# A change to a kernel

A Trainium2 kernel in raw Bass. Each change is traced through the code before it is run; then its result is given, and at the end why.

## The inputs

From the reference program:

~~~python
D_MODEL = 1024
BATCH = 1
SEQ = 1024
DEPTH = 1
DEC_BATCH = 8
DEC_SEQ = 8
PAST_LEN = 8192
PAGE_SIZE = 128
EPS = 1e-6
CONV_W = 4
LRU_WIDTH = D_MODEL
LRU_BLOCKS = 16
LRU_BLOCK = LRU_WIDTH // LRU_BLOCKS
LRU_C = 8.0
GLA_HEADS = 4
GLA_DK = D_MODEL // (2 * GLA_HEADS)
GLA_DV = D_MODEL // GLA_HEADS
GLA_RANK = 16
GLA_TAU = 16.0
GLA_CHUNK = 64
SSD_HEADS = 16
SSD_HEADDIM = D_MODEL // SSD_HEADS
SSD_WIDTH = SSD_HEADS * SSD_HEADDIM
SSD_GROUPS = 2
SSD_STATE = 64
SSD_CHUNK = 64
SSD_CONV_CH = SSD_WIDTH + 2 * SSD_GROUPS * SSD_STATE
MEM_TOKENS = 256
XA_HEADS = 4
XA_HD = D_MODEL // XA_HEADS
D_FF = 256 * (-(-(8 * D_MODEL) // (3 * 256)))
N_BRANCH = 3
IN_SIZES = (LRU_WIDTH, LRU_WIDTH,
            GLA_HEADS * GLA_DK, GLA_HEADS * GLA_DK, GLA_HEADS * GLA_DV, GLA_HEADS * GLA_DV, GLA_RANK,
            SSD_WIDTH, SSD_CONV_CH, SSD_HEADS,
            N_BRANCH * D_MODEL)
N_IN = sum(IN_SIZES)
kernel_name = 'hybrid_lru_gla_ssd_decoder_step'
~~~

The reference program's inputs, by name, type and shape:

~~~text
x_prompt: float32 [1, 1024, 1024]
x_sample: float32 [8, 8, 1024]
mem_prompt: float32 [1, 256, 1024]
state_lru_h: float32 [1, 8, 1024]
state_lru_conv: float32 [1, 8, 3, 1024]
state_gla_S: float32 [1, 8, 4, 128, 256]
state_ssd_h: float32 [1, 8, 16, 64, 64]
state_ssd_conv: float32 [1, 8, 3, 1280]
cache_mem_k: float32 [1, 8, 256, 4, 256]
cache_mem_v: float32 [1, 8, 256, 4, 256]
norm_mix: float32 [1, 1024]
w_in: float32 [1, 1024, 10528]
lru_conv_w: float32 [1, 4, 1024]
lru_conv_b: float32 [1, 1024]
lru_wa: float32 [1, 16, 64, 64]
lru_ba: float32 [1, 1024]
lru_wx: float32 [1, 16, 64, 64]
lru_bx: float32 [1, 1024]
lru_lambda: float32 [1, 1024]
w_lru_out: float32 [1, 1024, 1024]
gla_w_alpha: float32 [1, 16, 512]
gla_b_alpha: float32 [1, 512]
gla_norm: float32 [1, 256]
w_gla_out: float32 [1, 1024, 1024]
ssd_conv_w: float32 [1, 4, 1280]
ssd_conv_b: float32 [1, 1280]
ssd_dt_bias: float32 [1, 16]
ssd_a_log: float32 [1, 16]
ssd_d: float32 [1, 16]
ssd_norm: float32 [1, 1024]
w_ssd_out: float32 [1, 1024, 1024]
w_mix_out: float32 [1, 1024, 1024]
norm_xattn: float32 [1, 1024]
norm_mem: float32 [1, 1024]
w_xq: float32 [1, 1024, 1024]
w_xk: float32 [1, 1024, 1024]
w_xv: float32 [1, 1024, 1024]
w_xo: float32 [1, 1024, 1024]
norm_ffn: float32 [1, 1024]
w_ffn_gate: float32 [1, 1024, 2816]
w_ffn_up: float32 [1, 1024, 2816]
w_ffn_down: float32 [1, 2816, 1024]
norm_final: float32 [1024]
~~~

## The kernel

This version passes the check below. Parts that the changes do not touch are left out, as marked.

~~~python
from contextlib import ExitStack
import concourse.bass as bass
from concourse import mybir
F32 = mybir.dt.float32
F32R = mybir.dt.float32r
ALU = mybir.AluOpType
ACT = mybir.ActivationFunctionType
AX_X = mybir.AxisListType.X
P = 128
D = 1024
DT = D // P
LP = 1024
NB = 8
LS = 8
TS = NB * LS
T = LP + TS
TT = LP // P
# ... lines 18 to 106 left out
        jobs.extend([f"xp{c}"] + ([f"xs{c + 1}"] if c + 1 < TT else []) + [f"xv{c}"])
    jobs.extend([f"xs{TT}", f"xp{TT}", f"xv{TT}", "xw"])
    for t in range(DT):
        use([("xo", t * P)], f"xo{t}")
    jobs.append("fn")
    for c in range(FC + 1):
        for i in range(2 if c < FC else 0):
            use([("fg", (2 * c + i) * P)], f"fg{c}_{i}")
            use([("fu", (2 * c + i) * P)], f"fu{c}_{i}")
        for i in range(2 if c else 0):
            use([("fd", (c - 1, i))], *(f"fd{c - 1}_{t}" for t in range(4 * i, 4 * i + 4)))
    jobs.extend(f"yt{c}" for c in range(TT + 1))
    return w, jobs
WLIST, JOBS = plan()
JOB = {name: n for n, name in enumerate(JOBS)}
FIRST_W = {}
for _n, _tile in enumerate(WLIST):
    FIRST_W.setdefault(_tile[:2], _n)
NW_AT = {0: 0, 1: 32, 2: 74, 3: 108, 4: 148}
def build(nc, ins, outs, stop=99):
    I, O = ins, outs
    ctx = ExitStack()
    with ctx:
        def sb(name, shape, dt=F32):
            return ctx.enter_context(nc.sbuf_tensor(name, shape, dt))
        def sem(name):
            return ctx.enter_context(nc.semaphore(name))
        base = -(-nc.sbuf_base // 32) * 32
        arena = sb("arena", [P, (4 * DT * T) + SLOTS * DT * P + 8])
        def at(name, shape, dt, offset):
            return nc.alloc_sbuf_tensor_at(name, shape, dt, offset=base + offset)
        HALF = 4 * DT * T
        Hh = at("Hh", [P, DT, T], F32R, 0)
        Hl = at("Hl", [P, DT, T], F32R, HALF)
        Yh = at("Yh", [P, DT, T], F32R, 2 * HALF)
        Yl = at("Yl", [P, DT, T], F32R, 3 * HALF)
        YA = at("YA", [P, 2 * DT, T], F32, 2 * HALF)
        X = at("X", [P, DT, T], F32, 2 * HALF)
        XT = at("XT", [P, 2, TT + 1, P], F32, 3 * HALF + 24 * D)
        MNh = at("MNh", [P, DT, M], F32R, 3 * HALF)
        MNl = at("MNl", [P, DT, M], F32R, 3 * HALF + 4 * DT * M)
        KM = at("KM", [P, 2, D], F32, 3 * HALF + 8 * DT * M)
        Q = at("Q", [P, DT, T], F32, 3 * HALF)
        Fh = at("Fh", [P, 2, 2, T], F32R, 3 * HALF)
        Fl = at("Fl", [P, 2, 2, T], F32R, 3 * HALF + 16 * T)
        Wh = sb("Wh", [P, SLOTS, DT, P], F32R)
        Wr = at("Wr", [P, SLOTS, DT, P], F32, 4 * HALF)
        Wl = at("Wl", [P, SLOTS, DT, P], F32R, 4 * HALF)
        WK = sb("WK", [P, 8 * WT])
        ident = sb("ident", [P, P])
        ones = sb("ones", [P, P])
        m_le = sb("m_le", [P, P])
        m_gt = sb("m_gt", [P, P])
        m_ch = sb("m_ch", [P, P])
        s_le = sb("s_le", [TS, TS])
        s_gt = sb("s_gt", [TS, TS])
        seqcol = sb("seqcol", [TS, NB])
        seqm = sb("seqm", [P, NB, TS], mybir.dt.bfloat16)
        YT = sb("YT", [P, T // 2])
        rmask = YT[:].bitcast(mybir.dt.bfloat16)
        PV = sb("PV", [P, DT, NROW])
        PQ = sb("PQ", [P, CT, QROW])
        SC = sb("SC", [P, DT, 3])
        CB = sb("CB", [P, DT, 36])
        CQ = sb("CQ", [P, CT, 27])
        NSC = sb("NSC", [P, DT])
        LAM = sb("LAM", [P, 4, DT])
        EPSC = sb("EPSC", [P, 1])
        ST = sb("ST", [P, 48])
        def wk(i, n=WT, off=0):
            return WK[:, i * WT + off:i * WT + off + n]
        PS = ctx.enter_context(nc.psum_tensor("PS", [P, 2, 3, 512], F32))
        PM = ctx.enter_context(nc.psum_tensor("PM", [P, 2, 512], F32))
        DTK = wk(7, 288).rearrange("p (s c h) -> p s c h", s=2, c=TT + 1)
        H_ssd = wk(7, 512, 288)
        CBM = wk(7, 256, 800)
        DBC = wk(7, SH, 1056)
        DTB, ALOG = wk(7, SH, 1072), wk(7, SH, 1088)
        DAB = wk(6, 128, D)
        CZ = wk(6, 512).rearrange("p (b t) -> p b t", b=NB)
        YI = [wk(7, 512, 288), wk(0, 512)]
        Yhf = at("Yhf", [P, DT, T], F32, 2 * HALF)
        Ylf = at("Ylf", [P, DT, T], F32, 3 * HALF)
        def MI(k):
            return wk((6, 7, 2)[k % 3] if k < DT - 2 else 4 + k % 2)[:, 0:T]
        def EC(c):
            return wk(4, 32, D + 48 * (c % 2))
        def WJ(c):
            return wk(4, 16, D + 48 * (c % 2) + 32)
        def EL(c):
            return wk(4, 16, D + 96 + 16 * (c % 2)) if c < TT else wk(3, 128, D)
        def YZ(q):
            return wk(4, 512, q % 2 * 512)[0:P if q < 2 * TT else TS]
        def RM(q):
            c, g = divmod(q, 2)
            n = P if c < TT else TS
            if g == 0:
                return Ylf[0:n, :, c * P:c * P + n]
            return wk(6)[0:n, 0:8 * n].rearrange("p (h i) -> p h i", h=8)
        def pairs(ap):
            return ap.rearrange("p (k a d) -> p k a d", k=4, a=2)
        def XDT(q):
            c, g = divmod(q, 2)
            if g == 0 and c < TT:
                return Yhf[:, 0:4, c * P:(c + 1) * P].rearrange("p k (a d) -> p k a d", a=2)
            if g == 0:
                return Yhf[0:TS, :, LP:T].rearrange("p (k a) d -> p k a d", a=2)
            return pairs(wk(5, 512)) if c < TT else pairs(wk(1, 512)[0:TS])
        def XW(q):
            c, g = divmod(q, 2)
            if g == 0:
                return Yhf[:, 4:8, c * P:(c + 1) * P]
            return wk(5, 512, 512).rearrange("p (k w) -> p k w", k=4)
        VF = wk(7, D).rearrange("p (k m) -> p k m", k=4)
        MV = WK[:, 2 * WT:2 * WT + 2 * D].rearrange("p (m f) -> p m f", m=2)
        KT_m = WK[:, 0:DT * M].rearrange("p (k m) -> p k m", k=DT)
        KVb = [WK[:, i * 2 * WT:i * 2 * WT + 2 * D].rearrange("p (m f) -> p m f", m=2) for i in range(2)]
        KTb = WK[:, 4 * WT:4 * WT + DT * M].rearrange("p (k m) -> p k m", k=DT)
        PZb = WK[:, 4 * WT:4 * WT + 2 * DT * 120].rearrange("p (a k t) -> p a k t", a=2, k=DT)
        QZb = WK[:, 6 * WT:6 * WT + 2 * DT * 120].rearrange("p (a k t) -> p a k t", a=2, k=DT)
        def Pr(c):
            return wk(4 + c % 2 if c < TT else 6, D)
        def PrT(c):
            return wk(6 + c % 2 if c < TT else 7, D).rearrange("p (k t) -> p k t", k=DT)
        merged = nc.dram_tensor("merged", (3, DT, P, T), F32, kind="Internal").ap()
        dt_scr = nc.dram_tensor("dt_scr", (SH, T), F32, kind="Internal").ap()
        x_scr = nc.dram_tensor("x_scr", ((TT + 1) * P, D), F32, kind="Internal").ap()
        z_scr = nc.dram_tensor("z_scr", ((TT + 1) * P, D), F32, kind="Internal").ap()
        ps_ready = [sem("ps_ready0"), sem("ps_ready1")]
        ps_free = [sem("ps_free0"), sem("ps_free1")]
        w_loaded = [sem(f"w_loaded{i}") for i in range(SLOTS)]
        w_split = sem("w_split")
        w_hi = sem("w_hi")
        masks = sem("masks")
        act_chain = sem("act_chain")
        dve_chain = sem("dve_chain")
        packs = sem("packs")
        packs_zero = sem("packs_zero")
        stored = sem("stored")
        pack_cols = sem("pack_cols")
        NMASK = 25
        NPACK = 18
        NW = NW_AT[stop] if stop in NW_AT else len(WLIST)
        def ready(eng, name):
            n = JOB[name]
            eng.wait_ge(ps_ready[n % 2], n // 2 + 1)
        def read(eng, name):
            n = JOB[name]
            eng.wait_ge(ps_free[n % 2], n // 2 + 1)
        def free_set(eng, name):
            n = JOB[name]
            if n >= 2:
                eng.wait_ge(ps_free[n % 2], n // 2)
        def branch_done(eng, b):
            if b == 0:
                eng.wait_ge(S("y_lo"), DT)
            elif b == 1:
                eng.wait_ge(S("gy_lo"), GH)
            else:
                eng.wait_ge(S("sy_lo"), 2 * (TT + 1))
        def sum_stored(eng, b, t):
            eng.wait_ge(S(f"m_put{t % 2}"), 16 * (b * DT // 2 + t // 2 + 1))
        def pset(name):
            return PS[:, JOB[name] % 2]
        def done(ins, name):
            ins.then_inc(ps_ready[JOB[name] % 2], 1)
# ... lines 273 to 276 left out
        def S(name):
            if name not in sems:
                sems[name] = sem(name)
            return sems[name]
# ... lines 281 to 306 left out
            def link(ins):
                chain[0] += 1
                ins.then_inc(masks, 1)
                pool.wait_ge(masks, chain[0])
# ... lines 311 to 385 left out
        def _(pe):
# ... lines 387 to 431 left out
            for c in range(TT + 1):
                n = P if c < TT else TS
                pe.wait_ge(S("x_scaled"), c + 1)
# ... lines 435 to 735 left out
            def spread(i, name):
                pe.wait_ge(S("nrm_rs"), i + 1)
                free_set(pe, name)
                for c in range(TT + 1):
                    n = P if c < TT else TS
                    mm = pe.matmul(pset(name)[:, c // 3, c % 3 * P:c % 3 * P + n],
                                   ST[0:n, c:c + 1].broadcast_to([n, P]), ident[0:n, 0:n], start=True, stop=True)
# ... lines 743 to 921 left out
                    mm = turn(pset(name)[0:n, k // 4, k % 4 * P:(k % 4 + 1) * P], X[:, k, c * P:c * P + n], P)
                done(mm, name)
        @block.scalar
        def _(act):
            chain = [0]
            def link(ins):
                chain[0] += 1
                ins.then_inc(act_chain, 1)
                act.wait_ge(act_chain, chain[0])
            def sync_chain():
                act.wait_ge(act_chain, chain[0])
            def all_groups(name, dst, func, bias=0.0, scale=1.0):
                ready(act, name)
                for g, (t0, n) in enumerate(GROUPS):
                    ins = act.activation(dst[:, t0:t0 + n], pset(name)[:, g, 0:n], func, bias=bias, scale=scale)
                freed(ins, name)
                read(act, name)
            def store(dst, src):
                n_stores[0] += 1
                act.dma_start(dst, src).then_inc(stored, 16)
            def out_jobs(b):
                def put(t):
                    act.wait_ge(S(f"m_new{b}"), t + 1)
                    act.dma_start(merged[b, t], wk(4 + t % 2)[:, 0:T]).then_inc(S(f"m_put{t % 2}"), 16)
                for t in range(DT):
                    if b > 0:
                        if t >= 2:
                            act.wait_ge(S(f"m_new{b}"), t - 1)
                        else:
                            branch_done(act, b)
                        sum_stored(act, b - 1, t)
                        act.dma_start(wk(2 + t % 2)[:, 0:T], merged[b - 1, t]).then_inc(S(f"m_get{t % 2}"), 16)
                    if t >= 2:
                        read(act, f"ob{b}_{t - 2}")
                    else:
                        branch_done(act, b)
                    all_groups(f"og{b}_{t}", wk(t % 2), ACT.Tanh, scale=0.5)
                    if t and (b < 2 or t <= DT - 2):
                        put(t - 1)
                if b < 2:
                    put(DT - 1)
                    return
                def get(k):
                    sum_stored(act, 2, k)
                    act.dma_start(MI(k), merged[2, k]).then_inc(S(f"mi_in{k % 3}"), 16)
                for k in range(3):
                    if k == 2:
                        act.wait_ge(S("m_new2"), DT - 1)
                    get(k)
                for k in range(DT):
                    if k < DT - 2:
                        act.wait_ge(S(f"mi_in{k % 3}"), 16 * (k // 3 + 1))
                    else:
                        act.wait_ge(S("m_new2"), k + 1)
                    act.activation(Hh[:, k], MI(k), ACT.Copy).then_inc(S("mi_hi"), 1)
                    if k + 3 < DT - 2:
                        act.wait_ge(S("mi_lo"), k + 1)
                        get(k + 3)
            act.wait_ge(packs_zero, 2)
            for row, name, n in ((R_CW, "lru_conv_w", CW), (R_CB, "lru_conv_b", 1), (R_BA, "lru_ba", 1),
                                 (R_BX, "lru_bx", 1), (R_LAM, "lru_lambda", 1), (R_NMIX, "norm_mix", 1),
                                 (R_NX, "norm_xattn", 1), (R_NFFN, "norm_ffn", 1), (R_NMEM, "norm_mem", 1),
                                 (R_NSSD, "ssd_norm", 1)):
                src = I[name][0] if n > 1 else I[name]
                act.dma_start(wk(0)[row:row + n, 0:D], src).then_inc(packs, 16)
            act.dma_start(wk(0)[R_NFIN:R_NFIN + 1, 0:D], I["norm_final"].unsqueeze(0)).then_inc(packs, 16)
            act.dma_start(wk(0)[R_CONV:R_CONV + NB * HIST, 0:D],
                          I["state_lru_conv"][0].rearrange("b k f -> (b k) f")).then_inc(packs, 16)
            act.dma_start(wk(0)[R_H0:R_H0 + NB, 0:D], I["state_lru_h"][0]).then_inc(packs, 16)
            act.dma_start(wk(0)[R_GLA:R_GLA + 1, 0:GH * DK], I["gla_b_alpha"]).then_inc(packs, 16)
            act.dma_start(wk(0)[R_GLA:R_GLA + 1, GH * DK:GH * DK + DV], I["gla_norm"]).then_inc(packs, 16)
            pq = WK[:, WT:WT + SCC]
            act.dma_start(pq[Q_CONV:Q_CONV + NB * HIST],
                          I["state_ssd_conv"][0].rearrange("b k f -> (b k) f")).then_inc(packs, 16)
            act.dma_start(pq[Q_CW:Q_CW + CW], I["ssd_conv_w"][0]).then_inc(packs, 16)
            act.dma_start(pq[Q_CB:Q_CB + 1], I["ssd_conv_b"]).then_inc(packs, 16)
            for i, name in enumerate(("lru_wa", "lru_wx")):
                blocks = I[name][0].rearrange("(t two) i j -> two i t j", two=2)
                for h in range(2):
                    act.dma_start(YA[64 * h:64 * h + 64, DT:2 * DT, i * P + 64 * h:i * P + 64 * h + 64],
# ... lines 1002 to 1033 stand in the diff
            act.activation(LAM[:, 1], PV[:, :, R_LAM], ACT.Relu, scale=-1.0)
            link(act.activation(LAM[:, 0], PV[:, :, R_LAM], ACT.Abs))
            act.activation(LAM[:, 0], LAM[:, 0], ACT.Exp, scale=-1.0).then_inc(S("lam_exp"), 1)
            xin = WK[:, 0:HIST + LP + NB * (HIST + LS)]
            xin_p = xin[:, 0:HIST + LP]
            xin_s = xin[:, HIST + LP:].rearrange("p (b c) -> p b c", b=NB)
            for t in range(DT):
                name = f"lx{t}"
                ready(act, name)
                if t:
                    act.wait_ge(S("conv"), t)
                else:
                    act.wait_ge(S("h_lo"), TT + 1)
                for g, (t0, n) in enumerate(GROUPS):
                    np_ = min(n, LP - t0)
                    ins = act.activation(xin_p[:, HIST + t0:HIST + t0 + np_], pset(name)[:, g, 0:np_], ACT.Copy)
                ins = act.activation(xin_s[:, :, HIST:], pset(name)[:, 2, LP - 768:T - 768]
                                     .rearrange("p (b l) -> p b l", b=NB), ACT.Copy)
                freed(ins, name)
                if t:
                    act.wait_ge(S("y_lo"), t)
                all_groups(f"lg{t}", wk(5), ACT.Copy)
                act.activation(wk(6)[:, 0:T], wk(5)[:, 0:T], ACT.Square).then_inc(S("g_sq"), 1)
                if t == 0:
                    act.wait_ge(S("sc"), 1)
                all_groups(f"lr{t}", wk(2), ACT.Tanh, bias=SC[:, t, 1:2], scale=0.5)
                link(act.activation(wk(3)[:, 0:T], wk(2)[:, 0:T], ACT.Tanh, bias=SC[:, t, 0:1], scale=SC[:, t, 0:1]))
                act.activation(wk(2)[:, 0:T], wk(2)[:, 0:T], ACT.Exp, bias=NSC[:, t:t + 1],
                               scale=NSC[:, t:t + 1]).then_inc(S("a"), 1)
                all_groups(f"li{t}", wk(4), ACT.Tanh, bias=SC[:, t, 2:3], scale=0.5)
                act.wait_ge(S("g_inner"), t + 1)
                act.activation(wk(6)[:, 0:T], wk(6)[:, 0:T], ACT.Tanh, scale=GELU_C).then_inc(S("g_tanh"), 1)
                act.wait_ge(S("u_var"), t + 1)
                act.activation(wk(3)[:, 0:T], wk(3)[:, 0:T], ACT.Sqrt, scale=0.25).then_inc(S("u_mult"), 1)
                act.wait_ge(S("y"), t + 1)
                act.activation(Yh[:, t], wk(5)[:, 0:T], ACT.Copy).then_inc(S("y_hi"), 1)
            ready(act, "lt")
            branch_done(act, 0)
            freed(act.activation(wk(2)[0:36, 0:D], pset("lt")[0:36, 0:2].rearrange("p a c -> p (a c)"), ACT.Copy), "lt")
            read(act, "lt")
            store(O["p_lru_conv"][0, 0], wk(2)[0:3, 0:D])
            store(O["s_lru_conv"][0].rearrange("b k f -> (b k) f"), wk(2)[3:27, 0:D])
            store(O["p_lru_h"][0:1, 0, :], wk(2)[27:28, 0:D])
            store(O["s_lru_h"][0], wk(2)[28:36, 0:D])
            out_jobs(0)
            if stop < 2:
                return
            for t in range(DT - 2, DT):
                sum_stored(act, 0, t)
            act.wait_ge(S("m_new0"), DT)
            V = WK[:, 6 * WT:8 * WT].rearrange("p (c v) -> p c v", c=TT + 1)
            KEt = wk(1).rearrange("p (c d) -> p c d", c=TT + 1)
            RS = [wk(2)[:, 0:T], wk(5)[:, 0:T]]
            def load_alpha(h):
                if h >= 2:
                    ready(act, f"ga{h - 2}")
                act.dma_start(CB[0:16].rearrange("p k c -> p (k c)")[:, h % 2 * P:h % 2 * P + P],
                              I["gla_w_alpha"][0, :, h * P:(h + 1) * P]).then_inc(S(f"wal{h % 2}"), 16)
            load_alpha(0)
            load_alpha(1)
            ready(act, "low")
            for g, (t0, n) in enumerate(GROUPS):
                ins = act.activation(wk(0)[0:16, t0:t0 + n], pset("low")[0:16, g, 0:n], ACT.Copy)
            freed(ins, "low")
            ready(act, "dt")
            for g, (t0, n) in enumerate(GROUPS):
                ins = act.activation(wk(1)[0:16, t0:t0 + n], pset("dt")[0:16, g, 0:n], ACT.Copy)
            freed(ins, "dt")
            read(act, "dt")
            act.dma_start(dt_scr, wk(1)[0:16, 0:T]).then_inc(S("dt_put"), 16)
            act.wait_ge(S("dt_put"), 16)
            for h in range(GH):
                A = [YA[:, i] for i in (2 * h, 2 * h + 1, DT + 2 * h, DT + 2 * h + 1)]
                on = lambda c: A[1][:, 256 + c % 2 * DV:256 + (c % 2 + 1) * DV]
                St = lambda c: A[2][:, c % 2 * DV:(c % 2 + 1) * DV]
                Sb = lambda b: A[3][:, b % 2 * DV:(b % 2 + 1) * DV]
                So = lambda b: A[3][:, 512 + b % 2 * DV:512 + (b % 2 + 1) * DV]
                name = f"ga{h}"
                ready(act, name)
                act.wait_ge(S("nb"), 1)
# ... lines 1114 to 1151 left out
                for c in range(TT + 1):
# ... lines 1153 to 1167 left out
                    st = ST[0:n, 24 + q % 2:25 + q % 2]
                    link(act.activation(on(c)[0:n], pset(name)[0:n, 0, 0:DV], ACT.Square, accum_out=st))
# ... lines 1170 to 1300 left out
            def roots_y(q):
                n = P if q < 2 * TT else TS
                act.wait_ge(S("y_gated"), q + 1)
                st = ST[0:n, 28 + q % 2:29 + q % 2]
                link(act.activation(YT[0:n, 0:512], YZ(q), ACT.Square, scale=0.5, accum_out=st))
# ... lines 1306 to 1389 left out
            def square(i, k):
                if k >= 2:
                    act.wait_ge(S("nrm_mm"), i * DT + k - 1)
                act.activation(wk(4 + k % 2)[:, 0:T], X[:, k], ACT.Square).then_inc(S("nrm_sq"), 1)
            def roots(i):
                act.wait_ge(S("nrm_mm"), (i + 1) * DT)
                act.activation(ST[:, 0:TT], PM[:, 0, 0:TT], ACT.Sqrt, bias=EPSC[:], scale=1.0 / D)
                act.activation(ST[0:TS, TT:TT + 1], PM[0:TS, 0, TT:TT + 1], ACT.Sqrt, bias=EPSC[0:TS], scale=1.0 / D)\
# ... lines 1398 to 1407 left out
            for t in range(DT):
# ... lines 1409 to 1412 left out
                if t == 1:
                    act.wait_ge(S("mem_in"), 16)
                    for i in range(2):
                        link(act.activation(wk(i)[:, 0:D], MV[:, i], ACT.Square, accum_out=ST[:, 30 + i:31 + i]))
                    act.activation(ST[:, 30:32], ST[:, 30:32], ACT.Sqrt, bias=EPSC[:], scale=1.0 / D)\
# ... lines 1418 to 1459 left out
            def probs(c):
# ... lines 1461 to 1465 left out
                for h in range(XH):
                    ins = act.activation(Pr(c)[0:n, h * M:(h + 1) * M], pset(name)[0:n, h // 2, h % 2 * M:(h % 2 + 1) * M],
                                         ACT.Exp, bias=ST[0:n, 32 + 4 * (c % 2) + h:33 + 4 * (c % 2) + h],
                                         scale=XD ** -0.5,
                                         accum_out=ST[0:n, 40 + 4 * (c % 2) + h:41 + 4 * (c % 2) + h])
# ... lines 1471 to 1537 left out
                    if q >= 4:
                        ready(act, f"fd{c - 2}_{DT - 1}")
                    act.activation(Fh[:, c % 2, i], wk(q % 4)[:, 0:T], ACT.Copy).then_inc(S("f_hi"), 1)
            for t in range(DT):
                read(act, f"fd{FC - 1}_{t}")
                square(2, t)
            roots(2)
            act.wait_ge(S("nrm_rs"), 3)
            for c in range(TT + 1):
                n = P if c < TT else TS
                name = f"yt{c}"
                ready(act, name)
                if c >= 2:
                    act.wait_ge(S(f"out{c % 2}"), 16 * (c // 2))
                freed(act.activation(wk(c % 2)[0:n, 0:D], pset(name)[0:n, 0:2].rearrange("p a c -> p (a c)"), ACT.Copy,
                                     scale=ST[0:n, c:c + 1]), name)
                read(act, name)
                y = O["y_prompt"][0, c * P:c * P + n] if c < TT else O["y_sample"].rearrange("b l f -> (b l) f")
                act.dma_start(y, wk(c % 2)[0:n, 0:D]).then_inc(S(f"out{c % 2}"), 16)
            act.wait_ge(S("out0"), 16 * 5)
            act.wait_ge(S("out1"), 16 * 4)
            act.wait_ge(stored, 16 * n_stores[0])
        @block.vector
        def _(dve):
            chain = [0]
            def link(ins):
                chain[0] += 1
                ins.then_inc(dve_chain, 1)
                dve.wait_ge(dve_chain, chain[0])
            def stt(out, in0, scalar, in1, op0, op1):
                return dve.scalar_tensor_tensor(out=out, in0=in0, scalar=scalar, in1=in1, op0=op0, op1=op1)
            MUL, ADD, SUB = ALU.mult, ALU.add, ALU.subtract
            def lo_sum(k):
                dve.wait_ge(S("mi_hi"), k + 1)
                dve.tensor_tensor(Hl[:, k], MI(k), Hh[:, k].bitcast(F32), SUB).then_inc(S("mi_lo"), 1)
            def out_jobs(b):
                for t in range(DT):
                    if b == 2 and t == DT - 1:
                        for k in range(DT - 2):
                            lo_sum(k)
                    th = wk(t % 2)
                    read(dve, f"og{b}_{t}")
                    ready(dve, f"ob{b}_{t}")
                    for g, (t0, n) in enumerate(GROUPS):
                        ins = stt(th[:, t0:t0 + n], th[:, t0:t0 + n], 1.0, pset(f"ob{b}_{t}")[:, g, 0:n], ADD, MUL)
                    freed(ins, f"ob{b}_{t}")
                    read(dve, f"ob{b}_{t}")
                    if t >= 2:
                        sum_stored(dve, b, t - 2)
                    if b == 0:
                        dve.tensor_scalar(wk(4 + t % 2)[:, 0:T], th[:, 0:T], 0.5, None, MUL).then_inc(S(f"m_new{b}"), 1)
                    else:
                        dve.wait_ge(S(f"m_get{t % 2}"), 16 * ((b - 1) * DT // 2 + t // 2 + 1))
                        stt(wk(4 + t % 2)[:, 0:T], th[:, 0:T], 0.5, wk(2 + t % 2)[:, 0:T], MUL, ADD)\
                            .then_inc(S(f"m_new{b}"), 1)
            def conv(xin_p, xin_s, dst, taps, bias, hist, tail):
                link(dve.tensor_copy(xin_s[:, :, 0:HIST], hist))
                for out, src in ((dst[:, 0:LP], lambda k: xin_p[:, k:k + LP]),
                                 (seqs(dst), lambda k: xin_s[:, :, k:k + LS])):
                    link(dve.tensor_scalar(out, src(0), taps[0], bias, MUL, ADD))
                    for k in range(1, CW):
                        link(stt(out, src(k), taps[k], out, MUL, ADD))
                link(dve.tensor_copy(tail[:, 0:HIST], xin_p[:, LP:LP + HIST]))
                return dve.tensor_copy(tail[:, HIST:HIST + NB * HIST].rearrange("p (b k) -> p b k", b=NB),
                                       xin_s[:, :, LS:LS + HIST])
            dve.memset(EPSC[:], EPS).then_inc(S("eps"), 1)
            dve.memset(wk(0)[0:NROW, 0:D], 0.0).then_inc(packs_zero, 1)
            dve.memset(YA[:, DT:2 * DT, 0:2 * P], 0.0).then_inc(packs_zero, 1)
            ready(dve, "pk0")
            freed(dve.tensor_copy(PV[:], pset("pk0")[:, 0, 0:DT * NROW].rearrange("p (k r) -> p k r", k=DT)), "pk0")
            ready(dve, "pk1")
            freed(dve.tensor_copy(PQ[:], pset("pk1")[:, 0, 0:CT * QROW].rearrange("p (k r) -> p k r", k=CT)), "pk1")
            read(dve, "pk0")
            read(dve, "pk1")
            def lo_x(c):
                n = P if c < TT else TS
                dve.wait_ge(S("h_hi"), c + 1)
                dve.tensor_tensor(Hl[:, :, c * P:c * P + n], wk(7)[:, 0:DT * n].rearrange("p (k t) -> p k t", k=DT),
                                  Hh[:, :, c * P:c * P + n].bitcast(F32), SUB).then_inc(S("h_lo"), 1)
            def scale_x(c):
# ... lines 1618 to 1624 stand in the diff
                n = P if c < TT else TS
                if c + 1 <= TT:
                    scale_x(c + 1)
                if c:
                    lo_x(c - 1)
                    dve.wait_ge(S("h_lo"), c)
                ready(dve, f"xt{c}")
                for i in range(2):
                    ins = dve.tensor_tensor(
                        wk(7)[:, i * 4 * n:(i + 1) * 4 * n].rearrange("p (k t) -> p k t", k=4),
                        pset(f"xt{c}")[:, i].rearrange("p (k t) -> p k t", k=4)[:, :, 0:n],
                        PV[:, 4 * i:4 * i + 4, R_NMIX:R_NMIX + 1].broadcast_to([P, 4, n]), MUL)
                    if i == 0:
                        link(ins)
                freed(ins, f"xt{c}")
                read(dve, f"xt{c}")
            lo_x(TT)
            if stop < 1:
                return
            def atanh_of(e, s, s2, p):
                link(dve.tensor_scalar(s, e, 2.0, None, ADD))
                link(dve.reciprocal(s, s))
                link(dve.tensor_tensor(s, s, e, MUL))
                link(dve.tensor_tensor(s2, s, s, MUL))
                link(dve.tensor_scalar(p, s2, 1.0 / 15, None, MUL))
                for m in (13, 11, 9, 7, 5, 3):
                    link(stt(p, p, 1.0 / m, s2, ADD, MUL))
                link(stt(s, p, 1.0, s, ADD, MUL))
            dve.wait_ge(S("lam_exp"), 1)
            atanh_of(LAM[:, 0], LAM[:, 2], LAM[:, 3], NSC[:])
            link(stt(NSC[:], LAM[:, 2], 2.0, LAM[:, 1], MUL, ADD))
            link(dve.tensor_scalar(SC[:, :, 0], NSC[:], 4.0, None, MUL))
            link(dve.tensor_scalar(NSC[:], NSC[:], -4.0, None, MUL))
            dve.tensor_scalar(SC[:, :, 1:3], PV[:, :, R_BA:R_BX + 1], 0.5, None, MUL).then_inc(S("sc"), 1)
            xin = WK[:, 0:HIST + LP + NB * (HIST + LS)]
            xin_p = xin[:, 0:HIST + LP]
            xin_s = xin[:, HIST + LP:].rearrange("p (b c) -> p b c", b=NB)
            link(dve.memset(xin_p[:, 0:HIST], 0.0))
            xc, A, TZ, TI, G, GP, U = (wk(i)[:, 0:T] for i in range(1, 8))
            for t in range(DT):
                read(dve, f"lx{t}")
                conv(xin_p, xin_s, xc, [PV[:, t, R_CW + k:R_CW + k + 1] for k in range(CW)],
                     PV[:, t, R_CB:R_CB + 1], PV[:, t, R_CONV:R_CONV + NB * HIST].rearrange("p (b k) -> p b k", b=NB),
                     CB[:, t]).then_inc(S("conv"), 1)
                dve.wait_ge(S("g_sq"), t + 1)
                link(dve.tensor_scalar(GP, GP, 0.044715, 1.0, MUL, ADD))
                dve.tensor_tensor(GP, GP, G, MUL).then_inc(S("g_inner"), 1)
                dve.wait_ge(S("a"), t + 1)
                link(dve.tensor_tensor(U, A, A, MUL))
                stt(TZ, U, 1.0, TZ, ADD, MUL).then_inc(S("u_var"), 1)
                read(dve, f"li{t}")
                link(stt(TI, TI, 1.0, xc, ADD, MUL))
                dve.wait_ge(S("u_mult"), t + 1)
                link(dve.tensor_tensor(TI, TI, TZ, MUL))
                h0 = PV[:, t, R_H0:R_H0 + NB]
                link(dve.tensor_tensor(LAM[:, 0], seqs(A)[:, :, 0], h0, MUL))
                link(dve.tensor_tensor(seqs(TI)[:, :, 0], seqs(TI)[:, :, 0], LAM[:, 0], ADD))
                link(dve.memset(seqs(A)[:, :, 0:1], 0.0))
                link(dve.tensor_tensor_scan(U, A, TI, 0.0, MUL, ADD))
                dve.tensor_copy(CB[:, t, 27:28], U[:, LP - 1:LP])
                dve.tensor_copy(CB[:, t, 28:36], seqs(U)[:, :, LS - 1]).then_inc(S("cb"), 1)
                dve.wait_ge(S("g_tanh"), t + 1)
                link(stt(GP, GP, 1.0, G, ADD, MUL))
                stt(G, GP, 0.5, U, MUL, MUL).then_inc(S("y"), 1)
                dve.wait_ge(S("y"), t + 1)
                dve.wait_ge(S("y_hi"), t + 1)
                ins = dve.tensor_tensor(Yl[:, t], G, Yh[:, t].bitcast(F32), SUB)
                ins.then_inc(S("y_lo"), 1)
            out_jobs(0)
            if stop < 2:
                return
            V = WK[:, 6 * WT:8 * WT].rearrange("p (c v) -> p c v", c=TT + 1)
            KEt = wk(1).rearrange("p (c d) -> p c d", c=TT + 1)
            QT, KT = wk(3)[:, 0:T], wk(4)[:, 0:T]
            RS = [wk(2)[:, 0:T], wk(5)[:, 0:T]]
            RS2 = WK[:, 2 * WT:8 * WT].rearrange("p (a w) -> p a w", a=2)
            dve.tensor_scalar(LAM[:, 3, 0:GH], PV[:, 0:GH, R_GLA], -1.0, None, MUL).then_inc(S("nb"), 1)
            def chunks(ap, size):
                return ap.rearrange("p (a c) -> p a c", c=size)
            for h in range(GH):
# ... lines 1705 to 1722 left out
                dve.tensor_copy(ST[:, 0:16], chunks(A[2][:, 0:LP], GCH)[:, :, GCH - 1])
                link(dve.tensor_copy(ST[:, 16:24], seqs(A[2])[:, :, LS - 1]))
# ... lines 1725 to 1759 left out
                def update(e, part, b=None):
# ... lines 1761 to 1763 left out
                    stt(new, old, ST[:, i:i + 1], part, MUL, ADD)\
                        .then_inc(S("s_upd"), 1)
                    dve.wait_ge(S("s_upd"), e + 1)
                for c in range(TT + 1):
# ... lines 1768 to 1786 left out
                    st = ST[0:n, 24 + q % 2:25 + q % 2]
# ... lines 1788 to 1903 left out
            def scale_y(q):
                n = P if q < 2 * TT else TS
                dve.wait_ge(S("y_std"), q + 1)
                sc = ST[0:n, 28 + q % 2:29 + q % 2]
# ... lines 1908 to 1976 left out
            def inverses(i):
                dve.wait_ge(S("nrm_std"), i + 1)
                dve.reciprocal(ST[:, 0:TT], ST[:, 0:TT])
                dve.reciprocal(ST[0:TS, TT:TT + 1], ST[0:TS, TT:TT + 1]).then_inc(S("nrm_rs"), 1)
            dve.wait_ge(S("mem_std"), 1)
            link(dve.reciprocal(ST[:, 30:32], ST[:, 30:32]))
            for i in range(2):
                dve.tensor_scalar(MV[:, i], MV[:, i], ST[:, 30 + i:31 + i], None, MUL).then_inc(S("mem_scaled"), 1)
# ... lines 1985 to 2009 left out
            def maxima(c):
# ... lines 2011 to 2015 left out
                mx = ST[0:n, 32 + 4 * (c % 2):36 + 4 * (c % 2)]
# ... lines 2017 to 2019 left out
            def probs(c):
                n = P if c < TT else TS
                read(dve, f"xs{c}")
                sums = ST[0:n, 40 + 4 * (c % 2):44 + 4 * (c % 2)]
# ... lines 2024 to 2130 left out
~~~

## The check

Each version is built for the chip and then run in the instruction-level simulator with its race detector on. The run must end, and the outputs must be finite and agree with the reference within bounds. A version can fail by a data race, a semaphore race, a deadlock, NaN or inf, wrong values, a read of memory that it has not written, or a refusal by the build. The simulator fills memory that was never written with NaN and refuses most reads of bytes that still belong to an earlier tile.

## Change 1, to the kernel above

~~~diff
--- before.py
+++ after.py
@@ -1002,32 +1002,36 @@
                                   blocks[h]).then_inc(S("wax"), 16)
             def load_x(c):
                 n = P if c < TT else TS
-                if c >= 2:
-                    act.wait_ge(S("x_scaled"), c - 1)
+                if c >= 3:
+                    act.wait_ge(S("x_scaled"), c - 2)
                 x = I["x_prompt"][0, c * P:c * P + n] if c < TT else I["x_sample"].rearrange("b l f -> (b l) f")
-                act.dma_start(wk(3 + c % 2)[0:n, 0:D], x).then_inc(S(f"x_in{c % 2}"), 16)
-            load_x(0)
-            load_x(1)
+                act.dma_start(wk(2 + c % 3)[0:n, 0:D], x).then_inc(S(f"x_in{c % 3}"), 16)
+            for c in range(3):
+                load_x(c)
             def split_x(c):
                 n = P if c < TT else TS
                 read(act, f"xt{c}")
                 act.activation(Hh[:, :, c * P:c * P + n],
                                wk(7)[:, 0:DT * n].rearrange("p (k t) -> p k t", k=DT), ACT.Copy).then_inc(S("h_hi"), 1)
-            for c in range(TT + 1):
-                n = P if c < TT else TS
-                act.wait_ge(S(f"x_in{c % 2}"), 16 * (c // 2 + 1))
+            def roots_x(c):
+                n = P if c < TT else TS
+                act.wait_ge(S(f"x_in{c % 3}"), 16 * (c // 3 + 1))
                 if c >= 2:
                     ready(act, f"xt{c - 2}")
-                link(act.activation(wk(5 + c % 2)[0:n, 0:D], wk(3 + c % 2)[0:n, 0:D], ACT.Square,
+                link(act.activation(wk(5 + c % 2)[0:n, 0:D], wk(2 + c % 3)[0:n, 0:D], ACT.Square,
                                     accum_out=ST[0:n, c:c + 1]))
-                act.wait_ge(S("eps"), 1)
+                if c == 0:
+                    act.wait_ge(S("eps"), 1)
                 act.activation(ST[0:n, c:c + 1], ST[0:n, c:c + 1], ACT.Sqrt, bias=EPSC[0:n],
                                scale=1.0 / D).then_inc(S("x_std"), 1)
+            roots_x(0)
+            roots_x(1)
+            for c in range(TT + 1):
+                if c + 3 <= TT:
+                    load_x(c + 3)
                 if c + 2 <= TT:
-                    load_x(c + 2)
-                if c:
-                    split_x(c - 1)
-            split_x(TT)
+                    roots_x(c + 2)
+                split_x(c)
             if stop < 1:
                 return
             read(act, "pk0")
@@ -1618,7 +1622,7 @@
                 n = P if c < TT else TS
                 dve.wait_ge(S("x_std"), c + 1)
                 link(dve.reciprocal(ST[0:n, c:c + 1], ST[0:n, c:c + 1]))
-                dve.tensor_scalar(wk(5 + c % 2)[0:n, 0:D], wk(3 + c % 2)[0:n, 0:D], ST[0:n, c:c + 1], None, MUL)\
+                dve.tensor_scalar(wk(5 + c % 2)[0:n, 0:D], wk(2 + c % 3)[0:n, 0:D], ST[0:n, c:c + 1], None, MUL)\
                     .then_inc(S("x_scaled"), 1)
             scale_x(0)
             for c in range(TT + 1):
~~~

### Trace

1. Hunks in order.
- `load_x`: x slots go from `wk(3 + c % 2)` to `wk(2 + c % 3)`, so wk(2) is new. The semaphores become `x_in0..2`, and the reuse wait becomes `x_scaled >= c - 2` from c = 3.
- Three loads are issued up front instead of two.
- `roots_x(c)` takes the wait, Square and Sqrt out of the loop, and `eps` is waited on once.
- The new loop runs `load_x(c+3)`, `roots_x(c+2)`, `split_x(c)`, with roots 0 and 1 ahead of it.
- The DVE's `scale_x` reads `wk(2 + c % 3)`.

2. Does each load pair with the right count? Chunks 0, 3, 6 use `x_in0`, chunks 1, 4, 7 use `x_in1`, and chunks 2, 5, 8 use `x_in2`. `roots_x` waits for `16 * (c // 3 + 1)`: 16 for c = 0, 32 for c = 4, 48 for c = 8. `load_x(c+3)` is issued after `roots_x(c)` has waited on that semaphore, so one DMA at a time is in flight on each. This closes.

3. Is a slot overwritten while still read? `load_x(3)` writes wk(2) after `x_scaled >= 1`. That count comes from `scale_x(0)`, the DVE reader of chunk 0. The ACT reader, Square of chunk 0, finished earlier through `link`. In the middle, `load_x(6)` waits for 4, so `scale_x(3)` is done. Last, `load_x(8)` waits for 6, and chunk 5 was the previous owner of wk(4). This closes for x against x.

4. Is the scratch safe? `roots_x(c+2)` writes `wk(5 + c % 2)` after `ready(act, f"xt{c}")`, so PE has finished its transposes of chunk c. The DVE rewrite of the same bytes in `scale_x` waits for `x_std >= c + 1`, after the linked Square. For wk(7), the DVE waits `h_lo >= c` before it writes chunk c, and `lo_x(c-1)` itself waited for `h_hi`. Both close.

5. Can the new order form a cycle? ACT trip 0: `load_x(3)` needs `scale_x(0)`, which needs `x_std` 1, already given by `roots_x(0)`. `roots_x(2)` needs xt0, which follows `scale_x(0)`. `split_x(0)` needs the DVE's evacuation of xt0; the DVE's `scale_x(1)` ahead of it needs `x_std` 2, given by `roots_x(1)`.
Trip 4: `load_x(7)` and `roots_x(6)` need `scale_x(4)` and xt4. The DVE reaches `scale_x(4)` in its trip 3, behind `lo_x(1)` and `lo_x(2)`'s predecessors only, whose `h_hi` counts come from ACT trips 0 to 2.
Trip 8: only `split_x(8)` remains. The printed waits show no cycle.

6. Is one `eps` wait enough? The semaphore is only incremented by the EPSC memset, and ACT issues later activations behind its first wait. This closes.

7. Who else holds wk(2) when the loads start? `load_x(0)`, at c = 0, has no wait. Just before, on the same ACT stream, stands `pq = WK[:, WT:WT + SCC]`, with DMAs into `pq[Q_CONV:...]`, `pq[Q_CW:...]` and `pq[Q_CB:...]` from the SSD conv tensors. Their row width is `SSD_CONV_CH = 1024 + 2 * 2 * 64 = 1280`, so SCC is 1280.

8. How wide is WT? Its definition is left out, but the uses fix it closely. `KEt = wk(1).rearrange("p (c d) -> p c d", c=TT + 1)` needs WT to be a multiple of 9, with d = DK = 128 giving 1152. V over two slots with c = 9 gives 2304 / 9 = 256 = DV, which agrees. `DAB = wk(6, 128, D)` and `wk(3, 128, D)` end exactly at 1152. So pq spans columns 1152 to 2431, and wk(2) starts at column 2304. The last 128 columns of pq are `wk(2)[:, 0:128]`.

9. Does the first x load meet those bytes? `wk(2)[0:P, 0:D]` covers all 128 partitions and columns 2304 to 3327. It therefore covers the last 128 columns of every pq row: 24 history rows, 4 taps and 1 bias. The old slots, wk(3) and wk(4), start at column 3456 and never touched them.

10. Is there an order between the pq DMAs and the x DMA? Both are issued from ACT, but the printed code between them holds no wait on `packs`. The Trainium skill's DMA page says that DMAs through the same queue are not ordered in their writes, and that only the completion semaphore gives an order. So the two writes are unordered.

11. Is the reader ordered? The data in pq is turned by PE into the set `pk1`, which the DVE copies to PQ. ACT's first printed wait bearing on the packs is `read(act, "pk0")` after the whole x loop, well after `load_x(0)`. Nothing printed makes the x DMA wait for PE's transposes of the tenth column block. The PE lines are left out, but a wait there cannot hold back an ACT DMA already issued. The read of pq and the write of chunk 0 are therefore also unordered; if the x data won, the conv parameters of the last 128 SSD channels would be wrong as well.

12. Later uses of wk(2), such as `all_groups(f"lr{t}", wk(2), ...)`, come after `h_lo >= TT + 1`, so the x reads are over. This closes.

13. Weighing: the ring counts, scratch reuse and loop order hold. The fault is wk(2)'s first use, where chunk 0 lands on the tail of pq with no order against pq's loads or its PE reader. The overlap exists on every schedule, and the race detector should report it before the wrong values would be compared. The remaining doubt is the unprinted WT, which would have to be at least 1280 to clear pq. The forecast is a data race.

Verdict before the run: it fails with a data race (chance of passing: 5 in 100).

### Result

The version failed with a data race.

~~~text
RaceCondition: Single-core race (core 0)
WRITE(WK) without proper synchronization with prior op READ(WK) which is PE instruction #18, but this WRITE is only synchronized with PE instructions through #0. The current op is SDMA packets on HWDGE queue of Activation (qActDynamicHW) engines 0,1,2,3,4,5,6,7,8,9,10,11,12,13,14,15 (#22 on engine 0).
Prior Instruction I-1535 :  PE Matmult out=[dt.float32@PS_set+1797:[[3072, 128], [1, 29]]] in=[dt.float32@ident_set:[[128, 29], [1, 29]], dt.float32@WK_set+2304:[[9216, 29], [1, 128]]] start_tensor_calc=True stop_tensor_calc=True is_transpose=True tile_size=(32, 128) tile_position=(0, 0)  update:S[ps_ready1]++1
Current Instruction I-20033 : ACT DMACopy out=[dt.float32@WK_set+2304:[[9216, 128], [1, 1024]]] in=[dt.float32@in_x_prompt_set:[[1024, 128], [1, 1024]]] queue=qActDynamicHW mode=Copy oob_is_err=True cce_op=AluOpType.bypass single_packet=False ant_dge_precooked=True  update:S[x_in0]+=16
~~~

## Trying a fix

Steps 7 to 11 found this fault. `WK_set+2304` is the start of wk(2) and the last block of `pq`; the prior read is the tenth `pk1` transpose, whose completion raises `ps_ready1`. The current write is `load_x(0)`, which knows PE only through #0.

~~~diff
--- before.py
+++ after.py
@@ -1006,7 +1006,7 @@
                     act.wait_ge(S("x_scaled"), c - 2)
                 x = I["x_prompt"][0, c * P:c * P + n] if c < TT else I["x_sample"].rearrange("b l f -> (b l) f")
-                act.dma_start(wk(2 + c % 3)[0:n, 0:D], x).then_inc(S(f"x_in{c % 3}"), 16)
-            for c in range(3):
-                load_x(c)
+                act.dma_start(wk(2 + (c + 1) % 3)[0:n, 0:D], x).then_inc(S(f"x_in{c % 3}"), 16)
+            load_x(0)
+            load_x(1)
             def split_x(c):
                 n = P if c < TT else TS
@@ -1019,5 +1019,5 @@
                 if c >= 2:
                     ready(act, f"xt{c - 2}")
-                link(act.activation(wk(5 + c % 2)[0:n, 0:D], wk(2 + c % 3)[0:n, 0:D], ACT.Square,
+                link(act.activation(wk(5 + c % 2)[0:n, 0:D], wk(2 + (c + 1) % 3)[0:n, 0:D], ACT.Square,
                                     accum_out=ST[0:n, c:c + 1]))
                 if c == 0:
@@ -1027,4 +1027,6 @@
             roots_x(0)
             roots_x(1)
+            ready(act, "pk1")
+            load_x(2)
             for c in range(TT + 1):
                 if c + 3 <= TT:
@@ -1623,5 +1625,5 @@
                 dve.wait_ge(S("x_std"), c + 1)
                 link(dve.reciprocal(ST[0:n, c:c + 1], ST[0:n, c:c + 1]))
-                dve.tensor_scalar(wk(5 + c % 2)[0:n, 0:D], wk(2 + c % 3)[0:n, 0:D], ST[0:n, c:c + 1], None, MUL)\
+                dve.tensor_scalar(wk(5 + c % 2)[0:n, 0:D], wk(2 + (c + 1) % 3)[0:n, 0:D], ST[0:n, c:c + 1], None, MUL)\
                     .then_inc(S("x_scaled"), 1)
             scale_x(0)
~~~

Chunks 0 and 1 return to wk(3) and wk(4), clear of `pq`. Chunk 2 takes wk(2) only after `pk1` is complete, which also implies that the `pq` loads landed. All three slot expressions agree, and chunk c still reuses the slot of chunk c - 3. The new wait could deadlock only if `pk1` needed x, and the DVE already evacuates `pk1` before `scale_x(0)`. The left-out PE waits are the remaining risk, a small one. Chance of passing: 91 in 100.

The patched version passed the check.

The run confirms that the overlap is gone for chunk 0 and ordered for chunk 2; the patched version was not run on a chip. The patch cures the fault. It gives up one of the three loads up front: `load_x(2)` now follows both early roots and `pk1`. That `pk1` also implies landed `pq` loads rests on PE's left-out wait for the packs. No other printed place needs mending.

## Why change 1 failed

A write must be ordered after the earlier read of the same bytes, as the race detector's message says. Before the change, the x slots were wk(3) and wk(4), which start at column 3456, past the end of `pq`, so no order was needed. The one printed ACT wait before `load_x(0)`, on `packs_zero`, counts DVE memsets that precede the pack loads. Chunks 3 and 6 were held by `x_scaled`, which the DVE raises only after `read(dve, "pk1")`.

A chip would be exposed too: the engines run independently, so x data could replace the tail of `pq` before PE reads it (not run).

The trace in hindsight. The forecast of a data race was right, and steps 8, 9 and 11 decided it. The row of 9216 floats over eight slots settles `WT`, which step 13 still doubted. Step 5 is false in "whose `h_hi` counts come from ACT trips 0 to 2": `scale_x(4)` stands behind `lo_x(0)` and `lo_x(1)`, which need `h_hi` 2, from trips 0 and 1. Its finding of no cycle stands, since the patched version keeps the loop and passes. Step 10's pair, pq's own DMAs against the x DMA, is not what the message names. Step 11's "first printed wait bearing on the packs" overlooks `act.wait_ge(packs_zero, 2)`, which stands before the pack DMAs; that wait covers only DVE memsets. It also overlooks `x_scaled` in `load_x(3)`, which the DVE raises behind `pk1`. Neither holds chunk 0, so the finding stands.

To carry over. When a change gives a ring a new slot in a shared scratch buffer, work out the column ranges of the earlier views of that buffer, those that run past their own slot included. For each view that overlaps the new slot, find what orders the slot's first write after that view's last reads and writes of the shared bytes.
